# A change to a kernel

A Trainium2 kernel in raw Bass. Each change is traced through the code before it is run; then its result is given, and at the end why.

## The inputs

From the reference program:

~~~python
D_MODEL = 2048
BATCH = 1
SEQ = 512
DEPTH = 1
DEC_BATCH = 8
DEC_SEQ = 4
PAST_LEN = 2048
PAGE_SIZE = 128
N_HEADS = 8
N_KV_HEADS = 4
Q_PER_KV = N_HEADS // N_KV_HEADS
HEAD_DIM = 64
ROT_DIM = HEAD_DIM // 4
ROPE_THETA = 500000.0
Q_BLOCK = 128
ATT_WIDTH = N_HEADS * 2 * HEAD_DIM
KV_WIDTH = N_KV_HEADS * 2 * HEAD_DIM
LRU_WIDTH = 1024
LRU_BLOCKS = 8
LRU_BLOCK_W = LRU_WIDTH // LRU_BLOCKS
CONV_W = 4
LRU_C = 8.0
N_KEYS = 128
N_EXPERTS = N_KEYS * N_KEYS
PEER_HEADS = 8
PEER_TOPK = 16
PEER_KEY_DIM = 256
PEER_HALF = PEER_KEY_DIM // 2
PEER_POS_BLOCK = 128
RMS_EPS = 1e-6
OFF_Q = ATT_WIDTH
OFF_K = OFF_Q + KV_WIDTH
OFF_V = OFF_K + KV_WIDTH
OFF_L = OFF_V + LRU_WIDTH
OFF_GA = OFF_L + D_MODEL
IN_WIDTH = OFF_GA + D_MODEL
kernel_name = 'hybrid_diffattn_rglru_peer_step'
F32 = jnp.float32
~~~

The reference program's inputs, by name, type and shape:

~~~text
x_prompt: float32 [1, 512, 2048]
x_sample: float32 [8, 4, 2048]
cache_k: float32 [1, 160, 128, 4, 128]
cache_v: float32 [1, 160, 128, 4, 128]
state_conv: float32 [1, 8, 3, 1024]
state_h: float32 [1, 8, 1024]
page_table: int32 [8, 16]
norm1_g: float32 [1, 2048]
w_in: float32 [1, 2048, 7168]
lambda_q1: float32 [1, 64]
lambda_k1: float32 [1, 64]
lambda_q2: float32 [1, 64]
lambda_k2: float32 [1, 64]
subln_g: float32 [1, 128]
conv_w: float32 [1, 4, 1024]
conv_b: float32 [1, 1024]
lru_wa: float32 [1, 8, 128, 128]
lru_ba: float32 [1, 1024]
lru_wx: float32 [1, 8, 128, 128]
lru_bx: float32 [1, 1024]
lru_lambda: float32 [1, 1024]
w_att_up: float32 [1, 1024, 2048]
w_lru_up: float32 [1, 1024, 2048]
w_out: float32 [1, 2048, 2048]
norm2_g: float32 [1, 2048]
peer_wq: float32 [1, 2048, 2048]
peer_k1: float32 [1, 128, 128]
peer_k2: float32 [1, 128, 128]
peer_u: float32 [1, 16384, 2048]
peer_v: float32 [1, 16384, 2048]
final_g: float32 [2048]
~~~

## The kernel

This version passes the check below. Parts that the changes do not touch are left out, as marked.

~~~python
from contextlib import ExitStack, contextmanager
import numpy as np
import concourse.bass as bass
from concourse import mybir
F32 = mybir.dt.float32
I32 = mybir.dt.int32
U32 = mybir.dt.uint32
ALU = mybir.AluOpType
ACT = mybir.ActivationFunctionType
AX = mybir.AxisListType
P = 128
D = 2048
DC = D // P
SEQ, NB, NT = 512, 8, 4
TB = SEQ // P
NS = NB * NT
# ... lines 17 to 20 left out
LW, LB = 1024, 8
CW = 4
PAST, PAGE = 2048, 128
NK, PH, TOPK = 128, 8, 16
# ... lines 25 to 28 left out
HC = 256
COL_Q, COL_K, COL_V, COL_L, COL_GA, COL_GL = 0, 1024, 1536, 2048, 3072, 5120
NEG = -1e30
C_ID, C_CAUSAL, C_NEW, C_COMB, C_CS, C_ISC, C_REP, C_IOTA, C_ONE, C_PAGE, C_SEL, C_TOK = (
    0, 128, 256, 384, 448, 528, 530, 562, 690, 818, 819, 835)
C_END = 839
# ... lines 35 to 46 left out
    for tb in range(TB + 1):
# ... lines 48 to 62 left out
        self.eng, self.sem, self.n = eng, sem, 0
    def did(self, ins):
        ins.then_inc(self.sem, 1)
        self.n += 1
        return ins
    def settle(self):
        self.eng.wait_ge(self.sem, self.n)
TBS = [[0, 1], [2, 3, 4]]
GN = [256, 256 + NS]
# ... lines 72 to 82 stand in the diff
            return ctx.enter_context(nc.semaphore(name))
        AREA = 53100
        area = ctx.enter_context(nc.sbuf_tensor("area", [P, AREA], F32))
        PS = ctx.enter_context(nc.psum_tensor("PS", [P, 8, 512], F32))
        def at(off, words, spec=None, **dims):
            assert off + words <= AREA
            v = area[:, off:off + words]
            return v.rearrange(spec, **dims) if spec else v
        RING_AT, XN_AT, H0_AT, E0_AT = 0, 12288, 16384, 20480
        W_AT, X1_AT, L_AT, F_AT = 21312, 29504, 34112, 36416
        A_AT, KV_AT, K_AT = 44560, 46864, AREA - 1500
        assert K_AT == 51600
        ring = [at(RING_AT + s * D, D) for s in range(RING)]
        Xn = [at(XN_AT + s * D, D) for s in range(2)]
        h0 = at(H0_AT, 2 * D, "p (b n) -> p b n", b=2)
        h1 = at(X1_AT, 3 * D, "p (b n) -> p b n", b=3)
        eid0 = at(E0_AT, 256).bitcast(I32)
        gate0 = at(E0_AT + 256, 256)
        acts0 = at(E0_AT + 512, 256)
        W = at(W_AT, 8192, "p (s k n) -> p s k n", s=2, k=DC)
# ... lines 103 to 109 left out
        const = at(K_AT, C_END)
# ... lines 111 to 119 left out
        rstd = small(5)
# ... lines 121 to 125 left out
        stats = small(64)
        carry = small(LB * 4, "p (n c) -> p n c", n=LB)
# ... lines 128 to 135 left out
        steps_v = Steps(nc.vector, sem("vector_steps"))
        out_done = sem("out_done")
        outs = [0]
        def store(eng, dst, src):
            eng.dma_start(dst, src).then_inc(out_done, 16)
            outs[0] += 1
        w_in = io["w_in"][0].rearrange("(k p) n -> p k n", p=P)
# ... lines 143 to 145 left out
        w_q = io["peer_wq"][0].rearrange("(k p) n -> p k n", p=P)
# ... lines 147 to 152 left out
        def load_w(sp_, a, src):
            sp_.dma_start(W[:, a], src).then_inc(s_w[a], 16)
            loads[a] += 1
        def wait_w(pe, a):
            taken[a] += 1
            pe.wait_ge(s_w[a], 16 * taken[a])
# ... lines 159 to 167 stand in the diff
        for c in range(N_COLS):
            earlier = [e for e in range(c) if SLOT[e] == SLOT[c]]
            NTH.append(len(earlier) + 1)
            LAST.append(earlier[-1] if earlier else None)
        def end_of(table, tb):
            return max(c for c in range(N_COLS) if COLS[c][:2] == (table, tb)) + 1
        def slot_col(tile0, tile1, tb, j):
            tile, first = (tile0, tb * P) if tb < 2 else (tile1, (tb - 2) * P)
            return tile[:, first + j:first + j + 1]
        def fetch_rows(g_, upto):
            for c in range(fetched[0], min(upto, N_COLS)):
# ... lines 179 to 184 stand in the diff
                fetched[0] = c + 1
        def use_rows(v, upto):
            for c in range(used[0], upto):
                table, tb, j = COLS[c]
                row, act = ring[SLOT[c]], slot_col(acts0, acts1, tb, j)
                v.wait_ge(s_row[SLOT[c]], 16 * NTH[c])
                if table == 0:
                    v.tensor_tensor_reduce(row, row, Xn[(0, 1, 0, 1, 0)[tb]], 1.0, 0.0, ALU.mult, ALU.add,
                                           act).then_inc(s_used, 1)
                else:
                    dst = (h0[:, 0], None, None, h1[:, 1], Xn[1])[tb]
                    if c:
                        v.wait_ge(s_used, c)
                    v.scalar_tensor_tensor(dst, row, act, dst, ALU.mult, ALU.add).then_inc(s_used, 1)
                used[0] = c + 1
        def use_some(v, n):
            use_rows(v, used[0] + n)
        def act_cols(tile0, tile1, tb):
            n = P if tb < TB else NS
            tile, first = (tile0, tb * P) if tb < 2 else (tile1, (tb - 2) * P)
            return tile[:, first:first + n]
        gelus = [0]
        def gelu(act, tb):
            act.wait_ge(s_used, end_of(0, tb))
            a = act_cols(acts0, acts1, tb)
            act.activation(a, a, ACT.Gelu).then_inc(s_gelu, 1)
        def coefs(v, tb):
            gelus[0] += 1
            v.wait_ge(s_gelu, gelus[0])
            a = act_cols(acts0, acts1, tb)
            steps_v.did(v.tensor_tensor(a, a, act_cols(gate0, gate1, tb), ALU.mult))
            steps_v.settle()
# ... lines 217 to 287 left out
        def xnT_part(tb, d):
            g, first = (0, tb * P) if tb < 2 else (1, (tb - 2) * P)
# ... lines 290 to 292 left out
        with block_() as block:
# ... lines 294 to 305 left out
            def _(act):
# ... lines 307 to 316 left out
                act.activation(lam2, stats[:, 0:2], ACT.Exp).then_inc(s_lame, 1)
# ... lines 318 to 349 left out
        s_xc, s_gate, s_sig, s_la = sem("xc_ready"), sem("gates_psum"), sem("gates"), sem("log_a")
# ... lines 351 to 355 left out
        s_S, s_nb, s_p, s_dg = sem("scores"), sem("neg_max"), sem("exp"), sem("diagonals")
# ... lines 357 to 367 left out
        s_xr, s_o, s_hadd = sem("x_again"), sem("out_tile"), sem("h_tile")
# ... lines 369 to 375 stand in the diff
        xlP = at(41024, LB * 259, "p (n t) -> p n t", n=LB)
# ... lines 377 to 434 left out
        def stage1(g, columns):
            n_, tbs, nb, q0 = GN[g], TBS[g], NBG[g], 8 * NB0[g]
# ... lines 437 to 590 left out
        last = at(W_AT + 3840, LB * 36, "p (n c) -> p n c", n=LB)
# ... lines 592 to 710 left out
                    def scores(it):
                        h, qb = its[it]
                        if it >= 3:
                            pe.wait_ge(s_p, b0 + it - 2)
                        for c in range(2):
                            ins = pe.matmul(PS[:, c + 2 * (it % 3), 0:(qb + 1) * P], qT[g][64 * c:64 * c + 64, h, q_cols(qb)],
                                            kT[64 * c:64 * c + 64, h // 2, 0:(qb + 1) * P], start=True, stop=True)
                        ins.then_inc(s_S, 1)
# ... lines 719 to 961 left out
        def stage5(g, columns):
# ... lines 963 to 968 left out
            with block_() as block:
# ... lines 970 to 1029 left out
                def _(v):
# ... lines 1031 to 1043 left out
                    for i in range(NCH):
                        use_some(v, columns)
                        for x in range(2):
                            b = 2 * (i % 2) + x
                            dst = mT[g][:, 2 * i + x, :]
                            v.wait_ge(s_up, 16 * g + 2 * i + x + 1)
                            v.tensor_tensor(dst, sga[:, b, 0:n_], PS[:, b, 0:n_], ALU.mult).then_inc(s_mA, 1)
                            steps_v.did(v.tensor_tensor(sgl[:, b, 0:n_], sgl[:, b, 0:n_], PS[:, 4 + b, 0:n_], ALU.mult))
                            steps_v.settle()
                            v.tensor_tensor(dst, dst, sgl[:, b, 0:n_], ALU.add).then_inc(s_mB, 1)
        def stage6(g, columns):
            tbs, nb, o0 = TBS[g], NBG[g], 8 * NB0[g]
            h = (h0, h1)[g]
            with block_() as block:
# ... lines 1058 to 1088 left out
                def _(v):
# ... lines 1090 to 1092 left out
                    for c in range(NCH):
                        use_some(v, columns)
                        for i, tb in enumerate(tbs):
                            k = c * nb + i
# ... lines 1097 to 1104 stand in the diff
        def stage7(g, columns):
            tbs = TBS[g]
            h = (h0, h1)[g]
# ... lines 1108 to 1111 left out
            with block_() as block:
                @block.sync
                def _(sp_):
                    for a in range(2):
                        sp_.dma_start(kk[:, a, :], io[f"peer_k{a + 1}"][0]).then_inc(s_kk, 16)
                @block.scalar
                def _(act):
                    squares(act)
                    act.wait_ge(s_kkt, g + 1)
                    act.activation(kkT, PS[:, 4, 0:2 * NK].rearrange("p (a n) -> p a n", a=2), ACT.Copy).then_inc(s_kke, 1)
# ... lines 1122 to 1138 left out
                def _(pe):
                    pe.wait_ge(s_kk, 32 * (g + 1))
                    for a in range(2):
                        ins = pe.transpose(PS[:, 4, a * NK:(a + 1) * NK], kk[:, a, :], ident)
                    ins.then_inc(s_kkt, 1)
# ... lines 1144 to 1153 stand in the diff
            S2 = room(nb * 2 * NK, "p (b u n) -> p b u n", b=nb, u=2)
            cand = room(nb * SUMS, "p (b m) -> p b m", b=nb)
            cand2 = room(nb * SUMS, "p (b m) -> p b m", b=nb)
# ... lines 1157 to 1163 left out
            selp = room(32 * nb, "p (a m) -> p a m", a=2).bitcast(U32)
            selpf = room(32 * nb, "p (a m) -> p a m", a=2)
            pick = room(32 * nb, "p (a m) -> p a m", a=2)
# ... lines 1167 to 1178 stand in the diff
            with block_() as block:
                @block.sync
# ... lines 1181 to 1214 stand in the diff
                        if c:
                            scores(c - 1)
                @block.scalar
                def _(act):
# ... lines 1219 to 1240 stand in the diff
                        for i, u in tiles:
                            did(v.max_index(idx[:, i, u, 0:8], vals[:, i, u, 0:8], ks[i][:, u]))
# ... lines 1243 to 1249 stand in the diff
                        for i, u in tiles:
                            did(v.max_index(idx[:, i, u, 8:16], vals[:, i, u, 8:16], S2[:, i, u, :]))
# ... lines 1252 to 1271 left out
                        v.tensor_tensor(rel, best, best[:, :, 0:1].broadcast_to([P, nb, 16]), ALU.subtract).then_inc(s_rel, 1)
# ... lines 1273 to 1283 left out
                        for u in range(2):
# ... lines 1285 to 1289 left out
                            did(v.tensor_tensor(picked.rearrange("p (b k) i -> p b k i", b=nb),
                                                eq.rearrange("p (b k) i -> p b k i", b=nb),
                                                idxf[:, :, u, :].unsqueeze(2).broadcast_to([P, nb, 16, 16]), ALU.mult))
                            settle()
                            did(v.tensor_reduce(pick[:, u, :], picked, AX.X, ALU.add))
# ... lines 1295 to 1332 stand in the diff
        cut = at(49568, 2 * P, "p (a n) -> p a n", a=2).bitcast(U32)
# ... lines 1334 to 1346 stand in the diff
            order = [0, 1, 2, 4, 3]
# ... lines 1348 to 1353 stand in the diff
                if tb == 4:
                    act.wait_ge(s_sum, 1)
                    src = PS[0:np_, 0:4, :].rearrange("p a n -> p (a n)")
                else:
                    if tb in DENSE:
                        act.wait_ge(s_summed, 4)
                    else:
                        act.wait_ge(s_used, end_of(1, tb))
                    src = own(tb)
                if n:
                    act.wait_ge(s_root2, n)
                act.activation(junk2[0:np_], src, ACT.Square, accum_out=fsq[0:np_, tb:tb + 1]).then_inc(s_ysq, 1)
                act.wait_ge(s_ysq, n + 1)
                act.activation(frs[0:np_, tb:tb + 1], fsq[0:np_, tb:tb + 1], ACT.Sqrt, bias=eps[0:np_],
                               scale=1.0 / D).then_inc(s_root2, 1)
            with block_() as block:
                @block.sync
# ... lines 1371 to 1387 stand in the diff
                        store(sp_, yp[tb] if tb < TB else io["y_sample"].rearrange("b t d -> (b t) d"), own(tb))
                    sp_.wait_ge(out_done, 16 * outs[0])
                @block.gpsimd
                def _(g_):
# ... lines 1392 to 1397 stand in the diff
                            ins = act.activation(lists[:, a, P * b:P * (b + 1)], PS[:, 4, a * P:(a + 1) * P],
                                                 ACT.Copy, scale=scale)
                        ins.then_inc(s_lists, 1)
                        act.wait_ge(s_lists, b + 1)
                    def differences(k, t):
                        if k >= 2:
                            act.wait_ge(s_spread, k - 1)
# ... lines 1405 to 1411 left out
                    def keep(k, t):
                        act.wait_ge(s_spread, k + 1)
# ... lines 1414 to 1417 left out
                        ins.then_inc(s_kept, 1)
                    def build(half, blocks):
                        todo = batches(half, blocks)
# ... lines 1421 to 1426 left out
                    def take_sums(half):
                        act.wait_ge(s_chunk, NH1 * (half + 1))
# ... lines 1429 to 1441 stand in the diff
                    gelu(act, 4)
                    take_sums(1)
                    for n in range(5):
# ... lines 1445 to 1450 stand in the diff
                            pe.transpose(PS[:, 4, a * P:(a + 1) * P], cutf[:, a, :], ident)
                        pe.transpose(PS[:, 4, 2 * P:3 * P], act_cols(acts0, acts1, DENSE[b]), ident).then_inc(s_cutT, 1)
                    def build(half, blocks):
                        for k, t in batches(half, blocks):
                            pe.wait_ge(s_hot2, k + 1)
                            pe.wait_ge(s_hot1, k + 1)
                            if k >= 4:
                                pe.wait_ge(s_kept, k - 3)
# ... lines 1459 to 1461 left out
                            ins.then_inc(s_spread, 1)
                    def products(half):
                        pe.wait_ge(s_kept, 64 * (half + 1))
# ... lines 1465 to 1467 left out
                        for i in range(NH1):
                            n = NH1 * half + i
                            pe.wait_ge(s_vin[n % 3], 16 * (n // 3 + 1))
                            for b in range(2):
                                for q in range(4):
# ... lines 1473 to 1478 stand in the diff
                    build(0, [1])
# ... lines 1480 to 1486 left out
                    pe.wait_ge(s_used, end_of(1, 4))
                    for n in range(4):
                        ins = pe.matmul(PS[0:NS, n, :], const[:, C_REP:C_REP + NS], Xn[1][:, 512 * n:512 * (n + 1)],
                                        start=False, stop=True)
                    ins.then_inc(s_sum, 1)
# ... lines 1492 to 1501 stand in the diff
                        if k >= 2:
                            v.wait_ge(s_spread, k - 1)
                        at1 = iota[:, NH1 * half:NH1 * (half + 1)].unsqueeze(1).broadcast_to([P, 4, NH1])
                        did(v.tensor_tensor(hot1[:, k % 2], at1, lists[:, 0, t:t + 4].unsqueeze(2).broadcast_to([P, 4, NH1]),
                                            ALU.is_equal))
                        settle()
                        v.tensor_tensor(hot1[:, k % 2], hot1[:, k % 2],
                                        lists[:, 2, t:t + 4].unsqueeze(2).broadcast_to([P, 4, NH1]), ALU.mult).then_inc(s_hot1, 1)
                    def finish(n):
# ... lines 1511 to 1515 left out
                        src = own(tb) if tb < TB else PS[0:np_, 0:4, :].rearrange("p a n -> p (a n)")
                        v.scalar_tensor_tensor(own(tb), src, frs[0:np_, tb:tb + 1], fgb[0:np_],
# ... lines 1518 to 1559 stand in the diff
                    for n in range(4):
# ... lines 1561 to 1563 left out
        for g in range(2):
# ... lines 1565 to 1568 left out
                stage4(14, 6)
# ... lines 1570 to 1576 stand in the diff
        'lru_wx', 'lru_bx', 'lru_lambda', 'w_att_up', 'w_lru_up', 'w_out', 'norm2_g', 'peer_wq', 'peer_k1',
        'peer_k2', 'peer_u', 'peer_v', 'final_g']
# ... lines 1579 to 1581 left out
def kernel(**inputs):
# ... lines 1583 to 1585 left out
    arrays, io = {}, {}
    for name in _INS + ['const']:
        a = np.ascontiguousarray(inputs[name]) if name != 'const' else shape_constants()
        arrays[f"in_{name}_dram"] = a
        io[name] = nc.dram_tensor(f"in_{name}_dram", a.shape, mybir.dt.from_np(a.dtype), kind="ExternalInput").ap()
    for name, shape in _OUTS.items():
        io[name] = nc.dram_tensor(f"out_{name}_dram", shape, F32, kind="ExternalOutput").ap()
# ... lines 1593 to 1595 left out
~~~

## The check

Each version is built for the chip and then run in the instruction-level simulator with its race detector on. The run must end, and the outputs must be finite and agree with the reference within bounds. A version can fail by a data race, a semaphore race, a deadlock, NaN or inf, wrong values, a read of memory that it has not written, or a refusal by the build. The simulator fills memory that was never written with NaN and refuses most reads of bytes that still belong to an earlier tile.

## Change 1, to the kernel above

~~~diff
--- before.py
+++ after.py
@@ -72,11 +72,11 @@
 NBG = [2, 3]
 NB0 = [0, 2]
 RING, RING2 = 6, 5
-SEGS = ((0, 0, 0, 128), (0, 1, 0, 128), (1, 0, 0, 96), (0, 2, 0, 128), (1, 0, 96, 32), (0, 3, 0, 128),
-        (0, 4, 0, 32), (1, 4, 0, 32), (1, 3, 0, 128))
+SEGS = ((0, 0, 0, 128), (0, 1, 0, 128), (1, 0, 0, 128), (0, 2, 0, 128), (0, 3, 0, 128), (0, 4, 0, 32),
+        (1, 4, 0, 32), (1, 3, 0, 128))
 COLS = [(table, tb, j0 + j) for table, tb, j0, n in SEGS for j in range(n)]
 N_COLS = len(COLS)
-RING_END = 352
+RING_END = 384
 def build_trunk(nc, io):
     with ExitStack() as ctx:
         def sem(name):
@@ -159,9 +159,10 @@
         s_row = [sem(f"row_slot{s}_in") for s in range(RING)]
         s_used = sem("rows_used")
         s_gelu = sem("gelu")
-        eid1 = at(F_AT, GN[1]).bitcast(I32)
-        gate1 = at(F_AT + 288, GN[1])
-        acts1 = at(F_AT + 576, GN[1])
+        eid1 = at(44608, GN[1]).bitcast(I32)
+        gate1 = at(44608 + GN[1], GN[1])
+        acts1 = at(44608 + 2 * GN[1], GN[1])
+        s_route = sem("late_heads_routed")
         fetched, used = [0], [0]
         SLOT = [c % RING if c < RING_END else (c - RING_END) % RING2 for c in range(N_COLS)]
         NTH, LAST = [], []
@@ -179,6 +180,8 @@
                 table, tb, j = COLS[c]
                 if LAST[c] is not None:
                     g_.wait_ge(s_used, LAST[c] + 1)
+                if tb >= 2 and table == 0 and j % 16 == 0:
+                    g_.wait_ge(s_route, (0, PH, 2 * PH)[tb - 2] + j // 16 + 1)
                 g_.indirect_dma_start(ring[SLOT[c]], None, io[("peer_u", "peer_v")[table]][0],
                                       bass.IndirectOffsetOnAxis(ap=slot_col(eid0, eid1, tb, j), axis=0)
                                       ).then_inc(s_row[SLOT[c]], 16)
@@ -369,7 +372,7 @@
         s_kk, s_kkt, s_kke = sem("peer_keys_in"), sem("peer_keys_T"), sem("peer_keys_sbuf")
         s_qp, s_qpe = sem("query_tile"), sem("query_evac")
         s_ks, s_l1, s_rel, s_gexp = sem("key_scores"), sem("key_scores_read"), sem("gate_logits"), sem("gate_exp")
-        s_z4, s_g2 = sem("spare_rows_set"), sem("norm2_gain_in")
+        s_g2 = sem("norm2_gain_in")
         s_gf, s_eps, s_ysq, s_root2, s_y, s_sum = (sem("final_gain_in"), sem("eps_set"), sem("y_squares"),
                                                   sem("y_root"), sem("y_ready"), sem("samples_summed"))
         qk = at(F_AT, 3 * 1536, "p (b n) -> p b n", b=3)
@@ -1097,8 +1100,8 @@
                             v.wait_ge(s_o, o0 + k + 1)
                             dst = h[:rows(tb), i, HC * c:HC * (c + 1)]
                             v.tensor_tensor(dst, dst, PS[:rows(tb), k % 8, 0:HC], ALU.add).then_inc(s_hadd, 1)
-        kkT = at(45376, 2 * NK, "p (a n) -> p a n", a=2)
-        kk = at(45120, 2 * P, "p (a n) -> p a n", a=2)
+        kkT = at(46368, 2 * NK, "p (a n) -> p a n", a=2)
+        kk = at(46112, 2 * P, "p (a n) -> p a n", a=2)
         xsc = at(41024, 2 * D, "p (b n) -> p b n", b=2)
         gfb = at(41024, D)
         xn2T = mT
@@ -1144,10 +1147,9 @@
                     for i, tb in enumerate(tbs):
                         turn(pe, i, tb, xsc[:rows(tb), i % 2, :])
         SUMS = 8 * 16 + 8
-        def stage8(g):
-            tbs, nb, n_ = TBS[g], NBG[g], GN[g]
-            h = (h0, h1)[g]
-            at_ = [(0, KV_AT)[g]]
+        def stage8():
+            tbs, nb, n_ = TBS[0], NBG[0], GN[0]
+            at_ = [0]
             def room(words, spec=None, **dims):
                 at_[0] += words
                 return at(at_[0] - words, words, spec, **dims)
@@ -1167,12 +1169,8 @@
             rel = room(16 * nb, "p (b k) -> p b k", b=nb)
             gexp = room(16 * nb, "p (b k) -> p b k", b=nb)
             gsum = room(nb)
-            eidS = room(P).bitcast(I32)
-            gateS = room(P)
-            assert at_[0] <= (12288, K_AT)[g]
+            assert at_[0] <= 12288
             qc = at(43072, 2 * 2 * n_, "p (a u t) -> p a u t", a=2, u=2)
-            eidT = (eid0, room(256).bitcast(I32) if g else None)[g]
-            gateT = (gate0, room(256) if g else None)[g]
             def key_scores(c, i, u=slice(0, 2)):
                 bank = 4 + 2 * (c % 2) + i // 2
                 return PS[:, bank, (i % 2) * 2 * NK:(i % 2 + 1) * 2 * NK].rearrange("p (u n) -> p u n", u=2)[:, u]
@@ -1181,34 +1179,31 @@
                 def _(sp_):
                     sp_.dma_start(gfb, io["norm2_g"][0].partition_broadcast(P)).then_inc(s_g2, 16)
                     for c in range(2, PH):
-                        sp_.wait_ge(s_qp, 16 * g + 2 * (c - 1))
+                        sp_.wait_ge(s_qp, 2 * (c - 1))
                         load_w(sp_, c % 2, w_q[:, :, HC * c:HC * (c + 1)])
-                    if g == 0:
-                        for a in range(2):
-                            sp_.wait_ge(s_qp, 2 * (PH - 1 + a))
-                            load_w(sp_, a, w_in[:, :, COL_L + HC * a:COL_L + HC * (a + 1)])
+                    for a in range(2):
+                        sp_.wait_ge(s_qp, 2 * (PH - 1 + a))
+                        load_w(sp_, a, w_in[:, :, COL_L + HC * a:COL_L + HC * (a + 1)])
                 @block.tensor
                 def _(pe):
                     def queries(c):
                         wait_w(pe, c % 2)
                         for u in range(2):
                             if c >= 2:
-                                pe.wait_ge(s_qpe, 16 * g + 2 * (c - 2) + u + 1)
+                                pe.wait_ge(s_qpe, 2 * (c - 2) + u + 1)
                             for d in range(DC):
                                 ins = pe.matmul(PS[:, 2 * (c % 2) + u, 0:n_], W[:, c % 2, d, u * P:(u + 1) * P],
-                                                xn2T[g][:, d, :], start=d == 0, stop=d == DC - 1)
+                                                xn2T[0][:, d, :], start=d == 0, stop=d == DC - 1)
                             ins.then_inc(s_qp, 1)
                     def scores(c):
-                        pe.wait_ge(s_qpe, 16 * g + 2 * c + 2)
+                        pe.wait_ge(s_qpe, 2 * c + 2)
                         if c >= 2:
-                            pe.wait_ge(s_l1, 8 * g + c - 1)
+                            pe.wait_ge(s_l1, c - 1)
                         for i, tb in enumerate(tbs):
                             for u in range(2):
                                 ins = pe.matmul(key_scores(c, i, u)[0:rows(tb)], qc[:, c % 2, u, i * P:i * P + rows(tb)],
                                                 kkT[:, u, :], start=True, stop=True)
                         ins.then_inc(s_ks, 1)
-                    if g:
-                        pe.wait_ge(s_z4, 1)
                     for c in range(PH + 1):
                         if c < PH:
                             queries(c)
@@ -1219,22 +1214,18 @@
                     for c in range(PH + 1):
                         if c < PH:
                             for u in range(2):
-                                act.wait_ge(s_qp, 16 * g + 2 * c + u + 1)
+                                act.wait_ge(s_qp, 2 * c + u + 1)
                                 act.activation(qc[:, c % 2, u, :], PS[:, 2 * (c % 2) + u, 0:n_], ACT.Copy).then_inc(s_qpe, 1)
                         if c:
-                            act.wait_ge(s_rel, 8 * g + c)
+                            act.wait_ge(s_rel, c)
                             act.activation(gexp, rel, ACT.Exp).then_inc(s_gexp, 1)
                 @block.vector
                 def _(v):
                     did, settle = steps_v.did, steps_v.settle
                     tiles = [(i, u) for i in range(nb) for u in range(2)]
-                    if g:
-                        for c in range(2):
-                            ins = v.memset(key_scores(c, 2), 0.0)
-                        ins.then_inc(s_z4, 1)
                     for head in range(PH):
                         ks = [key_scores(head, i) for i in range(nb)]
-                        v.wait_ge(s_ks, 8 * g + head + 1)
+                        v.wait_ge(s_ks, head + 1)
                         for i, u in tiles:
                             did(v.max(vals[:, i, u, 0:8], ks[i][:, u]))
                         settle()
@@ -1243,7 +1234,7 @@
                         for i, u in tiles:
                             ins = v.match_replace(S2[:, i, u, :], vals[:, i, u, 0:8], ks[i][:, u], -3e38)
                         ins.then_inc(s_l1, 1)
-                        v.wait_ge(s_l1, 8 * g + head + 1)
+                        v.wait_ge(s_l1, head + 1)
                         for i, u in tiles:
                             did(v.max(vals[:, i, u, 8:16], S2[:, i, u, :]))
                         settle()
@@ -1295,38 +1286,23 @@
                         settle()
                         pk = pick.rearrange("p u (b k) -> p u b k", b=nb)
                         cols = slice(16 * head, 16 * head + 16)
-                        did(v.scalar_tensor_tensor(eidT.rearrange("p (b m) -> p b m", b=2)[:, :, cols],
+                        did(v.scalar_tensor_tensor(eid0.rearrange("p (b m) -> p b m", b=2)[:, :, cols],
                                                    pk[:, 0, 0:2], float(NK), pk[:, 1, 0:2], ALU.mult, ALU.add))
-                        if g:
-                            did(v.scalar_tensor_tensor(eidS[0:NS, cols], pk[0:NS, 0, 2], float(NK),
-                                                       pk[0:NS, 1, 2], ALU.mult, ALU.add))
-                        v.wait_ge(s_gexp, 8 * g + head + 1)
+                        v.wait_ge(s_gexp, head + 1)
                         did(v.tensor_reduce(gsum, gexp, AX.X, ALU.add))
                         settle()
                         did(v.reciprocal(gsum, gsum))
                         settle()
-                        did(v.tensor_tensor(gateT.rearrange("p (b m) -> p b m", b=2)[:, :, cols],
+                        did(v.tensor_tensor(gate0.rearrange("p (b m) -> p b m", b=2)[:, :, cols],
                                             gexp[:, 0:2], gsum[:, 0:2].unsqueeze(2).broadcast_to([P, 2, 16]), ALU.mult))
-                        if g:
-                            did(v.tensor_tensor(gateS[0:NS, cols], gexp[0:NS, 2],
-                                                gsum[0:NS, 2:3].broadcast_to([NS, 16]), ALU.mult))
-                        settle()
-                    if g:
-                        v.wait_ge(s_qp, 32)
-                        did(v.tensor_copy(eid1[:, 0:256], eidT))
-                        did(v.tensor_copy(gate1[:, 0:256], gateT))
-                        for q in range(4):
-                            for src, dst in ((eidS, eid1), (gateS, gate1)):
-                                did(v.tensor_copy(dst[NS * q:NS * (q + 1), 256:288], src[0:NS, NS * q:NS * (q + 1)]))
-                        settle()
-                    else:
-                        v.wait_ge(s_g2, 16)
-                        for b in range(2):
-                            did(v.scalar_tensor_tensor(Xn[b], h[:, b, :], rstd[:, b:b + 1], gfb, ALU.mult, ALU.mult))
-                        settle()
+                        settle()
+                    v.wait_ge(s_g2, 16)
+                    for b in range(2):
+                        did(v.scalar_tensor_tensor(Xn[b], h0[:, b, :], rstd[:, b:b + 1], gfb, ALU.mult, ALU.mult))
+                    settle()
         DENSE = (1, 2)
         NH1 = NK // 2
-        spread = [at(o, 32 * 256, "p (i t) -> p i t", i=32) for o in (W_AT, 37280)]
+        spread = [at(o, 32 * 256, "p (i t) -> p i t", i=32) for o in (W_AT, F_AT)]
         lists = at(35648, 3 * 256, "p (a t) -> p a t", a=3)
         hot2 = at(49568, 2 * 4 * NK, "p (b t n) -> p b t n", b=2, t=4)
         hot1 = at(50592, 2 * 4 * NH1, "p (b t n) -> p b t n", b=2, t=4)
@@ -1334,13 +1310,33 @@
         cutf = at(49568 + 2 * P, 2 * P, "p (a n) -> p a n", a=2)
         vrows = [at(o, D) for o in (45472, 47520, RING2 * D)]
         iota = const[:, C_IOTA:C_IOTA + NK]
-        fgb = at(43072, D)
+        fgb = Xn[0]
         junk2 = at(W_AT, D)
+        score3 = at(XN_AT + D, PH * 2 * NK, "p (c u n) -> p c u n", c=PH, u=2)
+        scoreS = [at(o, 2 * NK, "p (u n) -> p u n", u=2) for o in (K_AT + C_CAUSAL, 51104)]
+        prm_at = K_AT + C_END
+        left = at(E0_AT + 256, 2 * NK, "p (u n) -> p u n", u=2)
+        same = at(E0_AT + 256, 256, "p (m i) -> p m i", i=16)
+        picked1 = at(prm_at, 256, "p (m i) -> p m i", i=16)
+        best1 = at(prm_at + 256, 16)
+        sel1 = at(prm_at + 272, 16).bitcast(U32)
+        pick1 = at(prm_at + 288, 32, "p (a m) -> p a m", a=2)
+        cand1 = at(51360, SUMS)
+        vals1 = at(51360 + SUMS, 32, "p (u k) -> p u k", u=2)
+        idx1 = at(51392 + SUMS, 32, "p (u k) -> p u k", u=2).bitcast(U32)
+        idxf1 = at(51424 + SUMS, 32, "p (u k) -> p u k", u=2)
+        cand1b = at(K_AT + C_COMB, SUMS)
+        selp1 = stats[:, 0:32].rearrange("p (a m) -> p a m", a=2).bitcast(U32)
+        selpf1 = stats[:, 32:64].rearrange("p (a m) -> p a m", a=2)
+        gsum1 = carry.rearrange("p n c -> p (n c)")[:, 0:8]
+        qc1 = at(43072, 2 * 2 * GN[1], "p (a u t) -> p a u t", a=2, u=2)
         s_cut, s_cutT, s_lists = sem("list_parts"), sem("list_parts_T"), sem("lists_by_slot")
         s_diff, s_hot2, s_hot1 = sem("i2_differences"), sem("i2_one_hot"), sem("i1_coefficients")
-        s_spread, s_kept, s_xn = sem("spread_psum"), sem("spread_sbuf"), sem("g1_rows_normed")
+        s_spread, s_kept, s_xn = sem("spread_psum"), sem("spread_sbuf"), sem("third_block_rows")
         s_vin = [sem(f"v_chunk{n}_in") for n in range(3)]
         s_chunk, s_summed = sem("v_chunk_used"), sem("dense_sums_sbuf")
+        s_score3, s_g2s, s_g2b = sem("late_scores_sbuf"), sem("gain_for_samples"), sem("gain_for_block_3")
+        s_logits, s_exps = sem("late_gate_logits"), sem("late_gate_exp")
         def stage9():
             def own(tb):
                 return (h0[:, 0], h0[:, 1], h1[:, 0], h1[:, 1], h1[0:NS, 2])[tb]
@@ -1348,6 +1344,9 @@
             def batches(half, blocks):
                 first = 0 if half == 0 and blocks[0] == 0 else 32 if half == 0 else 64
                 return [(first + k, 128 * blocks[0] + 4 * k) for k in range(32 * len(blocks))]
+            def scores_at(c, i):
+                bank = 4 + 2 * (c % 2) + i // 2
+                return PS[:, bank, (i % 2) * 2 * NK:(i % 2 + 1) * 2 * NK].rearrange("p (u n) -> p u n", u=2)
             def root(act, n):
                 tb = order[n]
                 np_ = rows(tb)
@@ -1371,17 +1370,25 @@
                 def _(sp_):
                     def chunk(n):
                         sp_.dma_start(vrows[n % 3], io["peer_v"][0][NK * n:NK * (n + 1), :]).then_inc(s_vin[n % 3], 16)
+                    sp_.dma_start(gfb, io["norm2_g"][0].partition_broadcast(P)).then_inc(s_g2, 16)
+                    for c in range(2, PH):
+                        sp_.wait_ge(s_qp, 16 + 2 * (c - 1))
+                        load_w(sp_, c % 2, w_q[:, :, HC * c:HC * (c + 1)])
+                    sp_.wait_ge(s_ks, 2 * PH)
                     chunk(0)
                     chunk(1)
-                    sp_.wait_ge(s_used, RING_END - 4)
+                    sp_.wait_ge(s_used, RING_END)
                     chunk(2)
                     sp_.wait_ge(s_used, end_of(0, 2))
-                    sp_.dma_start(Xn[0][0:NS], io["norm2_g"][0].partition_broadcast(NS)).then_inc(s_g2, 16)
+                    sp_.dma_start(Xn[0][0:NS], io["norm2_g"][0].partition_broadcast(NS)).then_inc(s_g2s, 16)
+                    sp_.wait_ge(s_route, 2 * PH)
+                    sp_.dma_start(Xn[1], io["norm2_g"][0].partition_broadcast(P)).then_inc(s_g2b, 16)
                     for n in range(3, NK):
                         sp_.wait_ge(s_chunk, n - 2)
                         chunk(n)
-                    sp_.wait_ge(s_chunk, NK)
-                    sp_.dma_start(fgb, io["final_g"].partition_broadcast(P)).then_inc(s_gf, 16)
+                        if n == NK - 4:
+                            sp_.wait_ge(s_used, end_of(0, 4))
+                            sp_.dma_start(fgb, io["final_g"].partition_broadcast(P)).then_inc(s_gf, 16)
                     yp = io["y_prompt"][0].rearrange("(b p) d -> b p d", p=P)
                     for n, tb in enumerate(order):
                         sp_.wait_ge(s_y, n + 1)
@@ -1392,6 +1399,15 @@
                     fetch_rows(g_, N_COLS)
                 @block.scalar
                 def _(act):
+                    def keep_scores(c):
+                        act.wait_ge(s_ks, 8 + c + 1)
+                        q = slice(NS * (c % 4), NS * (c % 4 + 1))
+                        act.activation(score3[:, c], scores_at(c, 1), ACT.Copy)
+                        act.activation(scoreS[c // 4][q], scores_at(c, 2)[q], ACT.Copy).then_inc(s_score3, 1)
+                    def gate_exp(tb):
+                        act.wait_ge(s_logits, tb - 1)
+                        gates = act_cols(gate0, gate1, tb)
+                        act.activation(gates, gates, ACT.Exp).then_inc(s_exps, 1)
                     def by_slot(b):
                         act.wait_ge(s_cutT, b + 1)
                         for a, scale in ((0, 1.0), (1, -1.0), (2, 1.0)):
@@ -1429,13 +1445,23 @@
                         for b, dst in enumerate((h0[:, 1], h1[:, 0])):
                             act.activation(dst, PS[:, 4 * b:4 * b + 4, :].rearrange("p a n -> p (a n)"),
                                            ACT.Copy).then_inc(s_summed, 1)
+                    for c in range(PH + 1):
+                        if c < PH:
+                            for u in range(2):
+                                act.wait_ge(s_qp, 16 + 2 * c + u + 1)
+                                act.activation(qc1[:, c % 2, u, :], PS[:, 2 * (c % 2) + u, 0:GN[1]], ACT.Copy).then_inc(s_qpe, 1)
+                        if c:
+                            keep_scores(c - 1)
                     act.wait_ge(s_eps, 1)
                     act.wait_ge(s_xn, 1)
+                    gate_exp(2)
                     by_slot(0)
                     build(0, [0])
                     gelu(act, 2)
                     by_slot(1)
                     build(0, [1])
+                    gate_exp(3)
+                    gate_exp(4)
                     take_sums(0)
                     build(1, [0, 1])
                     gelu(act, 3)
@@ -1445,6 +1471,27 @@
                         root(act, n)
                 @block.tensor
                 def _(pe):
+                    def queries(c):
+                        wait_w(pe, c % 2)
+                        for u in range(2):
+                            if c >= 2:
+                                pe.wait_ge(s_qpe, 16 + 2 * (c - 2) + u + 1)
+                            for d in range(DC):
+                                ins = pe.matmul(PS[:, 2 * (c % 2) + u, 0:GN[1]], W[:, c % 2, d, u * P:(u + 1) * P],
+                                                xn2T[1][:, d, :], start=d == 0, stop=d == DC - 1)
+                            ins.then_inc(s_qp, 1)
+                    def scores(c):
+                        pe.wait_ge(s_qpe, 16 + 2 * c + 2)
+                        if c >= 2:
+                            pe.wait_ge(s_l1, 8 + c - 1)
+                            pe.wait_ge(s_score3, c - 1)
+                        q = slice(NS * (c % 4), NS * (c % 4 + 1))
+                        for u in range(2):
+                            pe.matmul(scores_at(c, 0)[:, u], qc1[:, c % 2, u, 0:P], kkT[:, u, :], start=True, stop=True)
+                            pe.matmul(scores_at(c, 1)[:, u], qc1[:, c % 2, u, P:2 * P], kkT[:, u, :], start=True, stop=True)
+                            ins = pe.matmul(scores_at(c, 2)[q, u], qc1[:, c % 2, u, 2 * P:GN[1]], kkT[:, u, :],
+                                            start=True, stop=True)
+                        ins.then_inc(s_ks, 1)
                     def turn_lists(b):
                         pe.wait_ge(s_cut, b + 1)
                         for a in range(2):
@@ -1473,6 +1520,13 @@
                                     ins = pe.matmul(PS[:, 4 * b + q, :], spread[i // 32][:, i % 32, P * b:P * (b + 1)],
                                                     vrows[n % 3][:, 512 * q:512 * (q + 1)], start=False, stop=i == NH1 - 1)
                             ins.then_inc(s_chunk, 1)
+                    for c in range(PH + 1):
+                        if c < PH:
+                            queries(c)
+                        if c:
+                            scores(c - 1)
+                    pe.wait_ge(s_l1, 2 * PH)
+                    pe.wait_ge(s_score3, PH)
                     turn_lists(0)
                     build(0, [0])
                     turn_lists(1)
@@ -1492,10 +1546,82 @@
                 @block.vector
                 def _(v):
                     did, settle = steps_v.did, steps_v.settle
+                    def top_keys(sc, from_psum):
+                        for u in range(2):
+                            did(v.max(vals1[:, u, 0:8], sc[:, u]))
+                        settle()
+                        for u in range(2):
+                            did(v.max_index(idx1[:, u, 0:8], vals1[:, u, 0:8], sc[:, u]))
+                        for u in range(2):
+                            ins = did(v.match_replace(left[:, u], vals1[:, u, 0:8], sc[:, u], -3e38))
+                        settle()
+                        for u in range(2):
+                            did(v.max(vals1[:, u, 8:16], left[:, u]))
+                        settle()
+                        for u in range(2):
+                            ins = v.max_index(idx1[:, u, 8:16], vals1[:, u, 8:16], left[:, u])
+                            if u == 1 and from_psum:
+                                ins.then_inc(s_l1, 1)
+                            else:
+                                did(ins)
+                    def best_pairs(logits):
+                        did(v.tensor_tensor(cand1[:, 0:P].rearrange("p (i j) -> p i j", i=8),
+                                            vals1[:, 0, 0:8].unsqueeze(2).broadcast_to([P, 8, 16]),
+                                            vals1[:, 1, :].unsqueeze(1).broadcast_to([P, 8, 16]), ALU.add))
+                        did(v.tensor_tensor(cand1[:, P:SUMS], vals1[:, 0, 8:16],
+                                            vals1[:, 1, 0:1].broadcast_to([P, 8]), ALU.add))
+                        settle()
+                        did(v.max(best1[:, 0:8], cand1))
+                        settle()
+                        did(v.max_index(sel1[:, 0:8], best1[:, 0:8], cand1))
+                        did(v.match_replace(cand1b, best1[:, 0:8], cand1, -3e38))
+                        settle()
+                        did(v.max(best1[:, 8:16], cand1b))
+                        settle()
+                        did(v.max_index(sel1[:, 8:16], best1[:, 8:16], cand1b))
+                        return v.tensor_tensor(logits, best1, best1[:, 0:1].broadcast_to([P, 16]), ALU.subtract)
+                    def experts(dst):
+                        did(v.tensor_copy(idxf1, idx1))
+                        settle()
+                        did(v.tensor_scalar(selp1[:, 0, :], sel1, 4, None, ALU.logical_shift_right))
+                        did(v.tensor_scalar(selp1[:, 1, :], sel1, 15, None, ALU.bitwise_and))
+                        settle()
+                        did(v.tensor_copy(selpf1, selp1))
+                        settle()
+                        did(v.scalar_tensor_tensor(pick1[:, 0, :], selpf1[:, 0, :], 8.0, selpf1[:, 1, :], ALU.is_ge, ALU.mult))
+                        settle()
+                        did(v.tensor_tensor(selpf1[:, 0, :], selpf1[:, 0, :], pick1[:, 0, :], ALU.add))
+                        did(v.tensor_tensor(selpf1[:, 1, :], selpf1[:, 1, :], pick1[:, 0, :], ALU.subtract))
+                        for u in range(2):
+                            settle()
+                            did(v.tensor_tensor(same, selpf1[:, u, :].unsqueeze(2).broadcast_to([P, 16, 16]),
+                                                const[:, C_IOTA:C_IOTA + 16].unsqueeze(1).broadcast_to([P, 16, 16]),
+                                                ALU.is_equal))
+                            settle()
+                            did(v.tensor_tensor(picked1, same, idxf1[:, u, :].unsqueeze(1).broadcast_to([P, 16, 16]), ALU.mult))
+                            settle()
+                            did(v.tensor_reduce(pick1[:, u, :], picked1, AX.X, ALU.add))
+                        settle()
+                        v.scalar_tensor_tensor(dst, pick1[:, 0, :], float(NK), pick1[:, 1, :], ALU.mult, ALU.add).then_inc(s_route, 1)
+                    def logits_done(ins, last):
+                        if last:
+                            ins.then_inc(s_logits, 1)
+                        else:
+                            did(ins)
+                    def gates_of(tb):
+                        v.wait_ge(s_exps, tb - 1)
+                        gates = act_cols(gate0, gate1, tb).rearrange("p (h k) -> p h k", k=16)
+                        nh = gates.shape[1]
+                        did(v.tensor_reduce(gsum1[:, 0:nh], gates, AX.X, ALU.add))
+                        settle()
+                        did(v.reciprocal(gsum1[:, 0:nh], gsum1[:, 0:nh]))
+                        settle()
+                        did(v.tensor_tensor(gates, gates, gsum1[:, 0:nh].unsqueeze(2).broadcast_to([P, nh, 16]), ALU.mult))
+                        settle()
                     def cut_list(b):
-                        experts = (eid0[:, P:2 * P], eid1[:, 0:P])[b].bitcast(U32)
-                        did(v.tensor_scalar(cut[:, 0, :], experts, 7, None, ALU.logical_shift_right))
-                        did(v.tensor_scalar(cut[:, 1, :], experts, NK - 1, None, ALU.bitwise_and))
+                        experts_ = (eid0[:, P:2 * P], eid1[:, 0:P])[b].bitcast(U32)
+                        did(v.tensor_scalar(cut[:, 0, :], experts_, 7, None, ALU.logical_shift_right))
+                        did(v.tensor_scalar(cut[:, 1, :], experts_, NK - 1, None, ALU.bitwise_and))
                         settle()
                         v.tensor_copy(cutf, cut).then_inc(s_cut, 1)
                     def coefficients(half, k, t):
@@ -1518,42 +1644,65 @@
                                                ALU.mult, ALU.mult).then_inc(s_y, 1)
                     v.memset(eps, EPS).then_inc(s_eps, 1)
                     v.wait_ge(s_g2, 32)
-                    for b in range(2):
-                        ins = v.scalar_tensor_tensor(Xn[b], h1[:, b, :], rstd[:, 2 + b:3 + b], gfb, ALU.mult, ALU.mult)
-                    ins.then_inc(s_xn, 1)
+                    v.scalar_tensor_tensor(Xn[0], h1[:, 0, :], rstd[:, 2:3], gfb, ALU.mult, ALU.mult).then_inc(s_xn, 1)
+                    v.wait_ge(s_xn, 1)
+                    for head in range(PH):
+                        v.wait_ge(s_ks, 8 + head + 1)
+                        top_keys(scores_at(head, 0), True)
+                        v.wait_ge(s_l1, 8 + head + 1)
+                        logits_done(best_pairs(gate1[:, 16 * head:16 * head + 16]), head == PH - 1)
+                        experts(eid1[:, 16 * head:16 * head + 16])
+                        use_rows(v, min(used[0] + 5, end_of(1, 0)))
                     cut_list(0)
-                    v.wait_ge(s_xn, 1)
-                    use_rows(v, RING_END)
+                    use_rows(v, end_of(1, 0))
                     v.wait_ge(s_lists, 1)
                     for k, t in batches(0, [0]):
                         coefficients(0, k, t)
                         use_some(v, 4)
+                    gates_of(2)
                     coefs(v, 2)
                     v.wait_ge(s_spread, 32)
+                    v.wait_ge(s_route, PH)
                     cut_list(1)
-                    use_some(v, 2)
-                    v.wait_ge(s_lists, 2)
-                    for k, t in batches(0, [1]):
-                        coefficients(0, k, t)
-                        if k % 2:
-                            use_some(v, 1)
-                    use_rows(v, end_of(1, 0))
-                    v.wait_ge(s_g2, 48)
+                    todo = batches(0, [1])
+                    for head in range(PH):
+                        v.wait_ge(s_score3, PH)
+                        top_keys(score3[:, head], False)
+                        settle()
+                        if head == 0:
+                            v.wait_ge(s_lists, 2)
+                        coefficients(0, *todo[4 * head])
+                        logits_done(best_pairs(gate1[:, P + 16 * head:P + 16 * head + 16]), head == PH - 1)
+                        coefficients(0, *todo[4 * head + 1])
+                        coefficients(0, *todo[4 * head + 2])
+                        experts(eid1[:, P + 16 * head:P + 16 * head + 16])
+                        coefficients(0, *todo[4 * head + 3])
+                    v.wait_ge(s_g2s, 16)
                     did(v.scalar_tensor_tensor(Xn[0][0:NS], h1[0:NS, 2, :], rstd[0:NS, 4:5], Xn[0][0:NS], ALU.mult, ALU.mult))
+                    v.wait_ge(s_g2b, 16)
+                    did(v.scalar_tensor_tensor(Xn[1], h1[:, 1, :], rstd[:, 3:4], Xn[1], ALU.mult, ALU.mult))
                     settle()
                     for q in range(1, 4):
                         did(v.tensor_copy(Xn[0][NS * q:NS * (q + 1)], Xn[0][0:NS]))
                     settle()
-                    use_some(v, 96)
+                    for r in range(2):
+                        use_some(v, 40)
+                        top_keys(scoreS[r], False)
+                        settle()
+                        logits_done(best_pairs(gate1[:, 256 + 16 * r:256 + 16 * r + 16]), r == 1)
+                        experts(eid1[:, 256 + 16 * r:256 + 16 * r + 16])
+                    use_some(v, 28)
                     for k, t in batches(1, [0, 1]):
                         coefficients(1, k, t)
-                        use_some(v, 1)
+                        if k % 5 < 4:
+                            use_some(v, 1)
                     use_rows(v, end_of(0, 4))
                     v.wait_ge(s_used, end_of(0, 3))
                     did(v.memset(Xn[1], 0.0))
                     settle()
-                    coefs(v, 3)
-                    coefs(v, 4)
+                    for tb in (3, 4):
+                        gates_of(tb)
+                        coefs(v, tb)
                     use_rows(v, end_of(1, 4))
                     use_some(v, 104)
                     v.wait_ge(s_gf, 16)
@@ -1570,7 +1719,8 @@
             stage5(g, 14 if g else 0)
             stage6(g, 7 if g else 0)
             stage7(g, 8 if g else 0)
-            stage8(g)
+            if g == 0:
+                stage8()
         stage9()
 _INS = ['x_prompt', 'x_sample', 'cache_k', 'cache_v', 'state_conv', 'state_h', 'page_table', 'norm1_g', 'w_in',
         'lambda_q1', 'lambda_k1', 'lambda_q2', 'lambda_k2', 'subln_g', 'conv_w', 'conv_b', 'lru_wa', 'lru_ba',
~~~

### Trace

1. Hunks in order.
- `SEGS`, `RING_END` 352→384: column order, `SLOT`, `s_used` counts.
- `eid1/gate1/acts1` move to words 44608..45472; new `s_route`.
- `fetch_rows`: new wait on `s_route` for table 0, tb ≥ 2.
- `s_z4` removed.
- `kkT` to 46368, `kk` to 46112.
- `stage8` runs for group 0 only; the `16 * g` and `8 * g` offsets, the memset of `key_scores(c, 2)` and the `eidS/gateS` copies go.
- `spread[1]` to `F_AT` (36416..44608); `fgb = Xn[0]`; new views `score3` (the bytes of `Xn[1]`), `scoreS`, `left`, `same`, `picked1`, `best1`, `sel1`, `pick1`, `cand1`, `vals1`, `idx1`, `idxf1`, `cand1b`, `selp1`, `selpf1`, `gsum1`, `qc1`; five new semaphores.
- stage9 sync: `gfb` load, `w_q` loads, chunk waits, `Xn` gain loads, `fgb` moved.
- stage9 scalar: `qc1` copies, `keep_scores`, `gate_exp`.
- stage9 tensor: `queries`, `scores`, banks 0-7.
- stage9 vector: `top_keys`, `best_pairs`, `experts`, `gates_of`, new order of `use_rows`.

2. Column counts. Table 0 tb0 is 0..127, tb1 128..255, (1,0) 256..383, (0,2) 384..511, (0,3) 512..639, (0,4) 640..671, (1,4) 672..703, (1,3) 704..831. `RING_END = 384 = end_of(1, 0)`. From 384 only slots 0..4 are used. `vrows[2]` is slot 5 (word 10240), and `chunk(2)` now waits `s_used ≥ 384`, which covers every reader of slot 5.
VectorE: after `use_rows(v, end_of(1, 0))` used is 384; 32 batches × 4 gives 512. Then 40, 40, 28 give 620. Batches k = 64..127 with `k % 5 < 4` skip k = 64, 69, ..., 124, 13 values, so 51 uses: 671, then `use_rows(end_of(0, 4))` reaches 672. Column 640 needs `s_route ≥ 17`, given in r = 0 at used 552; j = 16 needs 18, given at used 592. Both come before the columns are needed, so no cycle forms here.

3. Sample layout. Head c scores land in partitions `32*(c % 4)` of `scoreS[c // 4]`, so round r, columns 256+16r.., partition group q holds head 4r+q. All four quarters of each `scoreS` are written by `keep_scores`. `Xn[0]` is replicated over the four groups, and `gates_of(4)` normalises two groups of 16. The slot order differs from the old copies but is the same for `eid1` and `gate1`, and the sum over slots is unaffected.

4. PSUM banks in `scores`. Even c: i = 0, 1 in bank 4, i = 2 in bank 5; odd c: banks 6 and 7. Is a bank rewritten while read? `scores(c)` waits `s_l1 ≥ 8+c-1` and `s_score3 ≥ c-1`. For c = 2: `s_l1 ≥ 9` is head 0's last `max_index`, `s_score3 ≥ 1` is `keep_scores(0)`. For c = 7: 14 and 6, head 5. Reuse is covered. `turn_lists(0)` writes bank 4 only after `s_l1 ≥ 16` and `s_score3 ≥ 8`.
Second question: VectorE reads `scores_at(head, 0)` (bank 4, columns 0..255) and ScalarE reads `scores_at(c, 1)` (bank 4, columns 256..511), both released by `s_ks ≥ 8+c+1` alone. The Trainium skill, "PSUM — Partial Sum Buffer", says two engines on one bank × quadrant collide, read against read and disjoint columns included. On the chip this is a collision hazard; as memory accesses these are two reads of different bytes, so whether the check reports it is open.

5. `s_l1` in `top_keys`. With `from_psum` the last `max_index` raises `s_l1` and `v.wait_ge(s_l1, 8 + head + 1)` follows; head 0 waits 9, head 7 waits 16. Otherwise the caller settles. `vals1` and `idx1` are complete before `best_pairs` and `experts` read them.

6. `best1` across the end of `best_pairs`. The last line, `v.tensor_tensor(logits, best1, ...)`, reads `best1` after the `settle()` behind `max(best1[:, 8:16])`. When `last` is false it goes through `did` and the first `settle()` in `experts` covers it. When `last` is true it raises only `s_logits`, and VectorE never waits on `s_logits`. The next writer is `v.max(best1[:, 0:8], cand1)` in the next `best_pairs`. After tb 2, `gates_of(2)` waits `s_exps ≥ 1`, which follows ScalarE's wait on `s_logits ≥ 1`: closed. After head 7 of tb 3, the next write (r = 0) comes before `gates_of(3)`. Many settled VectorE instructions issued later stand between. A weak suspicion.

7. `pick1` and `dst` at the end of `experts`. The last instruction reads `pick1`, writes `eid1` and raises only `s_route`. The next `experts` writes `pick1[:, 0, :]` behind several settles; it is the same write-after-read pattern as step 6, head 0 to head 1. For the written `eid1`: `fetch_rows` waits `s_route`, and `cut_list(1)` is preceded by `v.wait_ge(s_route, PH)`. The reads are closed.

8. New SBUF aliases.
- `left/same` are `gate0` (E0_AT+256). They are overwritten at head 0, so `coefs(v, 0)` and `coefs(v, 1)` must be finished; those calls are in lines left out.
- `score3` is `Xn[1]`. ScalarE writes it from `keep_scores(0)`; the last reads of `Xn[1]` are columns 128..255 in earlier stages, whose counts are left out. The reload waits `s_route ≥ 16`, after head 7's `top_keys` settled, and VectorE waits `s_g2b`.
- `gfb` is 41024..43072, `qc1` 43072..44224, both inside `spread[1]`. `keep` writes come after `act.wait_ge(s_xn, 1)`, and TensorE's reads of `qc1` end at `s_ks = 16`, which `keep_scores(7)` waits for.
- `kkT` 46368..46624 lies in `vrows[0]` (45472..47520); `chunk(0)` waits `s_ks ≥ 16`.
- `scoreS[1]` 51104..51360 starts where `hot1` ends (50592+512). `cand1` ends 51496, `idxf1` ends 51592, below `K_AT` 51600.
- `cand1b` is const 384..520, short of `C_REP` 530 and `C_IOTA` 562. `scoreS[0]` is 128..384, clear of `C_ID`.
- `picked1..pick1` cover 52439..52759; what `small()` placed there, `rstd` and `eps` among the candidates, is left out.
- `eid1` at 44608 overlaps the room after `A_AT`; nothing printed writes it in stage9 besides `experts`.

9. Sync and weights. `load_w` for c = 2 waits `s_qp ≥ 18`, both groups of c = 0; c = 7 waits 28. `spread[0]` is `W`; `keep` follows ScalarE's wait `s_qp ≥ 32`. `s_g2` reaches 32 with the second `gfb` load. `Xn[0][0:NS]` is reloaded after `s_used ≥ 512`. `fgb = Xn[0]` is loaded at n = 124 after `s_used ≥ 672`, the last reader of `Xn[0]`; chunk 124 needs `products(1)`, which needs only the coefficients issued before used reaches 672.

10. ScalarE order for cycles. `gate_exp(2)` waits head 7, before `cut_list(0)`, fine. `build(0, [1])` needs the four `coefficients` per head, all 32 issued. `gate_exp(4)` waits r = 1, which needs only columns up to 592 and `s_g2s`, `s_g2b`, both issued by sync before its chunk loop. `coefficients(1, 64)` and `take_sums(0)` follow without a back edge. `keep_scores` has one increment on the second of two activations, both read only after `s_score3 ≥ 8`.

11. Weighing. No fault is certain in the printed lines: counts agree, no wait cycle appears, every new view has a writer. Possible faults in order of meeting: the shared bank-4 reads of step 4 at head 0, then the reads of steps 7 and 6. The riskiest written-then-reused access is `score3` over `Xn[1]`, closed by `sp_.wait_ge(s_route, 2 * PH)` and `v.wait_ge(s_g2b, 16)`. A pass is forecast, with a bank conflict or race as the main alternative.

Verdict before the run: it passes the check (chance of passing: 57 in 100).

### Result

The version failed with a data race.

~~~text
PsumBankConflict: PSUM bank conflict (core 0): Activation READ(PS) and the earlier DVE READ(PS) both use PSUM bank 4, partitions 0-31, and nothing orders them: the earlier instruction is DVE instruction #1925 and engine Activation is only synchronized with DVE instructions through #1921.
Prior Instruction I-18334 : DVE Max out=[dt.float32@area_set+51512:[[53100, 128], [1, 8]]] in=[dt.float32@PS_set+2176:[[4096, 128], [1, 128]]]  update:S[vector_steps]++1
Current Instruction I-14518 : ACT Activation wait:S[key_scores]>=9 out=[dt.float32@area_set+14336:[[53100, 128], [1, 256]]] in=[dt.float32@PS_set+2304:[[4096, 128], [1, 256]], 0, 1, 0] func=ActivationFunctionType.Copy 
~~~

## Trying a fix

Step 4 of the trace found this fault. Its shared bank 4 is the reported one: DVE instruction #1925, a `v.max` of head 0, against the first copy of `keep_scores(0)`, ordered only through #1921. Odd heads repeat it in bank 6. Tile 1 needs ScalarE's bank.

~~~diff
--- before.py
+++ after.py
@@ -1346,5 +1346,5 @@
                 return [(first + k, 128 * blocks[0] + 4 * k) for k in range(32 * len(blocks))]
             def scores_at(c, i):
-                bank = 4 + 2 * (c % 2) + i // 2
+                bank = 4 + 2 * (c % 2) + (i + 1) // 2
                 return PS[:, bank, (i % 2) * 2 * NK:(i % 2 + 1) * 2 * NK].rearrange("p (u n) -> p u n", u=2)
             def root(act, n):
~~~

Tile 0 stays in bank 4 or 6, read only by VectorE. Tiles 1 and 2 take the two halves of bank 5 or 7, read only by ScalarE. The waits on `s_l1` and `s_score3` still cover TensorE's rewrites, and each matmul starts and stops its own group, so no sum is lost. The remaining risk is a hidden second fault: left-out placements under `picked1`, or routing values. A pass is more likely than not. Chance of passing: 73 in 100.

The patched version passed the check.

The pass confirms that separating the readers by bank removes the reported conflict and that no second fault shows in the check. It cures the fault: VectorE keeps bank 4 or 6, ScalarE takes bank 5 or 7. It adds no wait and gives up no part of the change. The `key_scores` of `stage8` needs no mend. The left-out placements under `picked1` stay unread, and the patched version was not run on a chip.

## Why change 1 failed

The rule comes from the Trainium skill, "PSUM — Partial Sum Buffer": two engines that access one bank × quadrant at the same time collide, even in two reads of disjoint columns. Before the change, the same layout in `key_scores` was safe because its printed readers were all VectorE, while ScalarE's query copies read banks 0..3. Where such reads overlap on a chip, that page reports status 1004 and wrong read data.

The trace in hindsight. Step 4 found the exact pair and the rule, then left it undecided: "as memory accesses these are two reads of different bytes, so whether the check reports it is open". The check's list names a data race and no bank conflict; the result shows that an unordered bank conflict is reported as a data race. The printed waits settled that the pair is unordered, and the missing order is structural, at every head, so step 11's "No fault is certain in the printed lines" was false. The counts in steps 2 and 9 hold on recount. The same-engine reuse of `best1` and `pick1` in steps 6 and 7 stands unchanged in the patched version; the check accepted it, which settles nothing about the chip.

To carry over. When a change in raw Bass lets another engine read or write PSUM, compute the bank × quadrant of each engine's operand. If two of TensorE, ScalarE and VectorE share one and nothing orders their accesses, count it as a bank conflict, even for two reads of disjoint columns. Two readers that wait only on the producer's semaphore are not ordered against each other.
